# A change to a kernel

A Trainium2 kernel in Tile. Each change is traced through the code before it is run; then its result is given, and at the end why.

## The inputs

From the reference program:

~~~python
D_MODEL = 1024
BATCH = 1
SEQ = 512
DEPTH = 1
DEC_BATCH = 8
DEC_SEQ = 4
PAST_LEN = 4096
PAGE_SIZE = 128
D_CONV = D_MODEL
CONV_K = 31
D_RNN = 5 * D_MODEL // 4
RNN_HEADS = 16
RNN_HEAD_DIM = D_RNN // RNN_HEADS
RNN_CONV_K = 4
RG_C = 8.0
D_FF = 4 * D_MODEL
D_PLE = 256
LN_EPS = 1e-5
DN_ALPHA = (2.0 * DEPTH) ** 0.25
DN_BETA = (8.0 * DEPTH) ** -0.25
OFF_A_VAL = 0
OFF_A_GATE = OFF_A_VAL + D_CONV
OFF_B_X = OFF_A_GATE + D_CONV
OFF_B_GATE = OFF_B_X + D_RNN
OFF_G_A = OFF_B_GATE + D_RNN
OFF_G_B = OFF_G_A + D_MODEL
D_IN = OFF_G_B + D_MODEL
kernel_name = 'conformer_rglru_hybrid_step'
~~~

The reference program's inputs, by name, type and shape:

~~~text
x_prompt: float32 [1, 512, 1024]
x_sample: float32 [8, 4, 1024]
state_conv_a: float32 [1, 8, 30, 1024]
state_conv_b: float32 [1, 8, 3, 1280]
state_h: float32 [1, 8, 1280]
p_prompt: float32 [1, 1, 512, 256]
p_sample: float32 [1, 8, 4, 256]
w_in: float32 [1, 1024, 6656]
w_dw_a: float32 [1, 31, 1024]
b_dw_a: float32 [1, 1024]
ln_a_g: float32 [1, 1024]
ln_a_b: float32 [1, 1024]
w_proj_a: float32 [1, 1024, 1024]
w_dw_b: float32 [1, 4, 1280]
b_dw_b: float32 [1, 1280]
w_rg_a: float32 [1, 16, 80, 80]
b_rg_a: float32 [1, 16, 80]
w_rg_x: float32 [1, 16, 80, 80]
b_rg_x: float32 [1, 16, 80]
rg_lam: float32 [1, 1280]
w_proj_b: float32 [1, 1280, 1024]
w_out: float32 [1, 1024, 1024]
ln1_g: float32 [1, 1024]
ln1_b: float32 [1, 1024]
w_ff1: float32 [1, 1024, 4096]
w_ff2: float32 [1, 4096, 1024]
w_ple_gate: float32 [1, 1024, 1024]
w_ple_proj: float32 [1, 256, 1024]
ln2_g: float32 [1, 1024]
ln2_b: float32 [1, 1024]
~~~

## The kernel

This version passes the check below. Parts that the changes do not touch are left out, as marked.

~~~python
# ... lines 1 to 4 stand in the diff
from concourse import mybir
from concourse.masks import make_identity
from concourse._compat import with_exitstack
F32 = mybir.dt.float32
F32R = mybir.dt.float32r
AF = mybir.ActivationFunctionType
OP = mybir.AluOpType
AX = mybir.AxisListType
P = 128
SEQ, NB, NS = 512, 8, 4
T = SEQ + NB * NS
D, DR, DFF, DPLE = 1024, 1280, 4096, 256
HEADS, HD = 16, 80
CK, RK = 31, 4
# ... lines 19 to 21 left out
HALVES = ((256, 288), (0, 256))
SLOTS = 71
RAW_BUFS = 3
SPLIT_BUFS = 4
LOAD_AHEAD = 4
# ... lines 27 to 41 stand in the diff
RG_MOVES = (((1, 0, 80, 48),),
            ((0, 0, 0, 32), (2, 0, 112, 16)),
            ((1, 48, 0, 64), (3, 0, 64, 64)),
# ... lines 45 to 61 stand in the diff
def tile_hybrid_step(ctx: ExitStack, tc: tile.TileContext, I, O):
    nc = tc.nc
    ctx.enter_context(tc.manual_schedule())
    cpool = ctx.enter_context(tc.tile_pool(name="const", bufs=1))
    apool = ctx.enter_context(tc.tile_pool(name="act", bufs=SLOTS))
    wpool = ctx.enter_context(tc.tile_pool(name="wts", bufs=1))
    ppool = ctx.enter_context(tc.tile_pool(name="psum", bufs=1, space=bass.MemoryType.PSUM))
# ... lines 69 to 77 stand in the diff
        o, n = HALVES[h]
        return ps[:, PB + o:PB + o + n]
# ... lines 80 to 87 stand in the diff
    eps_t = cpool.tile([P, 1], F32, name="eps_t")
    G.memset(eps_t, EPS)
    ones_f = cpool.tile([P, P], F32, name="ones_f")
    G.memset(ones_f, 1.0 / D)
    S.activation(ones, ones_f, AF.Copy)
    specs = []
# ... lines 94 to 118 stand in the diff
    def split_hi():
        j = state["hi"]
        his[j] = parts(j, "hi")
        for t, raw in pieces(j, his[j]):
            S.activation(t, raw, AF.Copy)
        state["hi"] += 1
    def split_lo():
        j = state["lo"]
        if j in stacked:
            hi = his.pop(j)
            rows = slice(64, 96)
            V.tensor_sub(hi[0][rows], raws[j][rows, :specs[j][1]], hi[0][rows].bitcast(F32))
            raws.pop(j)
            splits[j] = (hi, None)
            state["lo"] += 1
            return
        lo, hi = parts(j, "lo"), his.pop(j)
        for (t, raw), th_ in zip(pieces(j, lo), hi):
            V.tensor_sub(t, raw, th_.bitcast(F32))
        raws.pop(j)
        splits[j] = (hi, lo)
        state["lo"] += 1
    def in_buffers(j):
# ... lines 142 to 210 stand in the diff
            w = next_chunk()
            nk = min(4, nkt - k0)
# ... lines 213 to 228 stand in the diff
        nch = nkt // 4
        for h in range(2):
            for j in range(nmt):
                if h == 0 and j % 2 == 0:
                    for _ in range(nch):
                        chunks.append(next_chunk())
                ps = mm_psum(f"psq{state['next']}_{h}_{j}")
# ... lines 236 to 247 stand in the diff
        (lo_eng or V).tensor_sub(lo, src, hi.bitcast(F32))
        return hi, lo
    w_in = I["w_in"][0]
    def plan_a(p):
        plan(w_in, D, 1024 + 256 * p, 1)
        plan(w_in, D, 256 * p, 1)
    def plan_rg(g):
        for gate_ in range(2):
            for part in range(2):
                rg_spec(g, gate_, part)
    PLANS = {"a": plan_a, "x": lambda p: plan(w_in, D, 2048 + 256 * p, 1), "g": lambda p: plan(w_in, D, 3328 + 256 * p, 1),
# ... lines 259 to 262 left out
    AT = {}
    for step in ORDER.split():
        AT[step] = len(specs)
        PLANS[step[0]](int(step[1]))
    RG_AT, PROJ_B, PROJ_A = (AT["r0"], AT["r1"]), AT["p0"], AT["q0"]
    OUT_AT = len(specs)
# ... lines 269 to 276 left out
    for kind, q in ff_order:
        if kind == 1:
            plan(I["w_ff1"][0], D, 1024 * q, 4)
        else:
            for p in range(4):
                for r in range(2):
                    w_spec(I["w_ff2"][0], 1024 * q + 512 * r, 4, 256 * p, 256)
    held.update(range(len(specs) - 4, len(specs)))
    x = []
    x_raw = {}
# ... lines 287 to 293 stand in the diff
    load_x([0])
    load_raw()
    load_x(range(1, 4))
    load_raw()
    load_x(range(4, 8))
    load_raw()
    split_hi()
    split_x([0])
    split_lo()
    split_x(range(1, 4))
    split_hi()
# ... lines 305 to 309 left out
    ctx_a = [apool.tile([P, 2, NB, CK - 1 + NS], F32, tag="act", name=f"ctx_a{j}") for j in range(4)]
# ... lines 311 to 313 left out
    ctx_b = cpool.tile([P, 10, NB, RK - 1 + NS], F32, name="ctx_b")
    c2 = cpool.tile([P, 10], F32, name="c2")
    nc4 = cpool.tile([P, 10], F32, name="nc4")
    hl = cpool.tile([P, 10, 1 + NB], F32, name="hl")
    def A(name, ct):
        j = CK + names_a.index(name)
        return par_a[:, j, ct:ct + 1]
    def R(name, ct, k=0):
        j = R_OFF[name] + k
        return par_r[:, j, ct:ct + 1]
# ... lines 324 to 334 stand in the diff
        for j in range(4):
            S.activation(ctx_a[j][:, :, :, 0:CK - 1],
                         stage[j][:, :2 * NB * (CK - 1)].rearrange("p (c b r) -> p c b r", c=2, r=CK - 1), AF.Copy)
    def param_math():
        lam = par_r[:, R_OFF["rg_lam"], :]
# ... lines 340 to 344 left out
        S.activation(e, al, AF.Exp, scale=-1.0)
        V.tensor_scalar(d, e, 2.0, None, op0=OP.add)
# ... lines 347 to 354 left out
        V.tensor_scalar(nl, nl, 0.0, None, op0=OP.max)
        V.scalar_tensor_tensor(s, s, 2.0, nl, op0=OP.mult, op1=OP.add)
        V.tensor_scalar(c2, s, 4.0, None, op0=OP.mult)
        V.tensor_scalar(nc4, s, -8.0, None, op0=OP.mult)
    class Norm:
        def __init__(self, name, tiles, total):
            self.n, self.t, self.total = name, tiles, total
            self.mu, self.rs = {}, {}
# ... lines 363 to 378 stand in the diff
        def center(self, h, ct):
            if self.v is None:
                self.v = act(self.n + "v")
            d = cols(self.t[ct], h)
            V.tensor_sub(d, d, self.mu[h])
            if ct == 0:
                S.activation(cols(self.v, h), d, AF.Square)
            else:
                if (ct, "sq") not in self.sq:
                    self.sq[ct, "sq"] = act(f"{self.n}sq{ct}")
                S.activation(cols(self.sq[ct, "sq"], h), d, AF.Square)
        def add_sq(self, h, ct):
# ... lines 391 to 398 stand in the diff
            V.reciprocal(cols(self.v, h), cols(self.v, h))
        def norm(self, h, ct, eng=None):
            d = cols(self.t[ct], h)
            (eng or V).tensor_mul(d, d, cols(self.v, h))
    sg, u, ca = [None] * 8, [None] * 8, [None] * 8
    sum_a = [None]
    out_a = {}
    todo = []
    def evac_gate_a(mt, ps, h):
        sg[mt] = act(f"sg{mt}")
        S.activation(sg[mt], tok(ps), AF.Sigmoid)
    def evac_val_a(mt, ps, h):
        u[mt] = act(f"u{mt}")
        V.tensor_mul(u[mt], tok(ps), sg[mt])
# ... lines 413 to 423 stand in the diff
        prod = {}
        def products():
            for t in range(NS):
                if t % 2 == 0:
                    prod[t // 2] = apool.tile([P, NB, 2, CK], F32, tag="act", name=f"prod{ct}_{t}")
                G.tensor_mul(prod[t // 2][:, :, t % 2, :], ctx_a[ct // 2][:, ct % 2, :, t:t + CK],
                             par_a[:, 0:CK, ct].unsqueeze(1).to_broadcast([P, NB, CK]))
        def reduce(t):
            cv = conv_s[:, ct, :].rearrange("p (b t) -> p b t", t=NS)
            V.tensor_reduce(cv[:, :, 2 * t:2 * t + 2], prod[t], op=OP.add, axis=AX.X)
        def first():
            ca[ct] = act(f"ca{ct}")
            S.activation(ca[ct][:, :SEQ], u[ct][:, :SEQ], AF.Identity, scale=wk(CK - 1), bias=A("b_dw_a", ct))
            S.activation(ca[ct][:, SEQ:], conv_s[:, ct, :], AF.Identity, bias=A("b_dw_a", ct))
        def tap(k):
            s = CK - 1 - k
# ... lines 440 to 464 stand in the diff
    load_raw()
    def run_a(p):
        pair(x, 2 * p, evac_gate_a)
        pair(x, 2 * p, evac_val_a)
        if p == 0:
# ... lines 470 to 480 stand in the diff
        G.tensor_copy(ctx_b[:, mt, :, RK - 1:], bx[mt][:, SEQ:].rearrange("p (b t) -> p b t", t=NS))
        G.tensor_copy(tb[:, mt, :], bx[mt][:, SEQ - 3:SEQ])
# ... lines 483 to 494 stand in the diff
        for m, d, r, n in RG_MOVES[ct - b0]:
            k = b0 + m
            if k not in spans:
# ... lines 498 to 513 stand in the diff
                               op0=OP.mult, op1=OP.add)
    def conv_b(ct):
        cb[ct] = act(f"cb{ct}")
        S.activation(cb[ct][:, :SEQ], bx[ct][:, :SEQ], AF.Identity, scale=R("w_dw_b", ct, RK - 1),
                     bias=R("b_dw_b", ct))
    def conv_b_sample(c0):
        ws = R_OFF["w_dw_b"]
        acc_, t = (cpool.tile([P, 2, NB, NS], F32, tag=f"cbs{i}", name=f"cbs{i}_{c0}", bufs=1) for i in range(2))
        for k in range(RK):
            w = par_r[:, ws + k, c0:c0 + 2].unsqueeze(2).unsqueeze(3).to_broadcast([P, 2, NB, NS])
            G.tensor_mul(t if k else acc_, ctx_b[:, c0:c0 + 2, :, k:k + NS], w)
            if k:
                G.tensor_add(acc_, acc_, t)
        for j in range(2):
            G.tensor_scalar(cb[c0 + j][:, SEQ:].rearrange("p (b t) -> p b t", t=NS), acc_[:, j], R("b_dw_b", c0 + j),
# ... lines 529 to 536 stand in the diff
    th, sq, aa, gg = ([None] * 10 for _ in range(4))
    def rg_group(g):
        b0 = 5 * g
        def prod(mt, w, isx):
            ps = mm_psum(f"rg{g}_{mt}_{isx}")
            ct = b0 + mt
            mm(ps, w[0], P * mt, cbs[ct], True, False)
            if mt % 2:
                mm(ps, w[0], 640 + P * (mt // 2), spans[ct], False, True, rows=112)
            else:
                mm(ps, w[1], P * (mt // 2), spans[ct], False, True, rows=96)
# ... lines 548 to 550 left out
            else:
                gg[ct] = act(f"gg{ct}")
                S.activation(gg[ct], tok(ps), AF.Sigmoid, bias=R("b_rg_x", ct))
                G.tensor_mul(gg[ct], gg[ct], cb[ct])
            fill()
        def decay_act(mt):
            ct = b0 + mt
            aa[ct] = act(f"aa{ct}")
            S.activation(aa[ct], th[ct], AF.Exp, scale=nc4[:, ct:ct + 1])
            S.activation(th[ct], th[ct], AF.Tanh, scale=c2[:, ct:ct + 1])
        def roots(mt):
# ... lines 562 to 576 stand in the diff
            def last():
# ... lines 578 to 585 stand in the diff
                lambda: V.tensor_scalar(aa[ct], aa[ct], -1.0, 1.0, op0=OP.mult, op1=OP.add),
                lambda: V.scalar_tensor_tensor(gg[ct], gg[ct], -1.0, sq[ct], op0=OP.mult, op1=OP.mult),
                lambda: V.tensor_mul(t8, a0, par_r[:, R_OFF["state_h"]:R_OFF["state_h"] + NB, ct]),
# ... lines 589 to 663 stand in the diff
        S.activation(sb[mt], tok(ps), AF.Sigmoid)
    def evac_projb(mt, ps, h):
        V.tensor_mul(sb[mt], tok(ps), sb[mt])
# ... lines 667 to 673 stand in the diff
        S.activation(sa[mt], tok(ps), AF.Sigmoid)
    mix = [None] * 8
    p_raw = []
    def load_rest():
# ... lines 678 to 700 stand in the diff
    res = [None] * 8
    sum1 = act("sum1")
    def evac_out(mt, ps, h):
        if res[mt] is None:
            res[mt] = act(f"res{mt}")
        r, st = cols(res[mt], h), cols(sum1, h)
        V.scalar_tensor_tensor(r, cols(x_raw[mt], h), ALPHA, tokh(ps, h), op0=OP.mult, op1=OP.add)
        if mt == 0:
            G.tensor_copy(st, r)
# ... lines 710 to 714 left out
    def center(n, h, cts):
        for ct in cts:
            n.center(h, ct)
            if ct:
                n.add_sq(h, ct - 1)
        if cts[-1] == 7:
            n.add_sq(h, 7)
    def finish1(h, cts, lo_cts):
        for ct in cts:
# ... lines 724 to 727 left out
        for ct in lo_cts:
# ... lines 729 to 773 left out
        V.scalar_tensor_tensor(a, cols(res[mt], h), ALPHA, a, op0=OP.mult, op1=OP.add)
# ... lines 775 to 780 left out
    def evac_ff1(q):
        hid[q] = [None] * 8
        def f(mt, ps, h):
            t = act(f"ff{q}_{mt}")
            S.activation(t, tok(ps), AF.Relu)
            S.activation(t, t, AF.Square)
            hid[q][mt] = split_act(t, f"hid{q}_{mt}")
        return f
    def evac_ff2(mt, ps, h):
        a = acc[mt] if h is None else cols(acc[mt], h)
        V.tensor_add(a, a, tok(ps) if h is None else tokh(ps, h))
    yp = O[0]
    ys = O[1]
    rows = {}
    stats = {}
# ... lines 796 to 802 stand in the diff
        return ps[:P if t < 4 else 32, a:b]
    def row_stats(t, j, ps):
        nr = P if t < 4 else 32
        if t not in stats:
            stats[t] = (cpool.tile([P, 3, 6], F32, tag="bn", name=f"bn{t}", bufs=3),
                        cpool.tile([P, 2], F32, tag="mv", name=f"mv{t}", bufs=3))
        V.bn_stats(stats[t][0][:nr, j, :], ps)
    def row_scale(t, n):
        nr = P if t < 4 else 32
# ... lines 812 to 815 left out
    def row_out(t, j, ps, beside_vector=False):
        nr = P if t < 4 else 32
        mean, scale = stats[t][1][:nr, 0:1], stats[t][1][:nr, 1:2]
        c = slice(512 * j, 512 * j + 512)
        g, b = rows["g"][:nr, c], rows["b"][:nr, c]
        y = act(f"y{t}_{j}")[:nr, :512]
        if beside_vector:
            shift = cpool.tile([P, 1], F32, name=f"shift{t}")
            V.scalar_tensor_tensor(shift[:nr], mean, -1.0, scale, op0=OP.mult, op1=OP.mult)
            S.activation(y, ps, AF.Identity, scale=scale, bias=shift[:nr])
            G.tensor_mul(y, y, g)
            G.tensor_add(y, y, b)
# ... lines 828 to 834 stand in the diff
        for j in range(2):
            row_stats(t, j, parts[j])
        row_scale(t, 2)
        for j in range(2):
            row_out(t, j, parts[j])
    early = {}
    def between3(h, j):
# ... lines 842 to 848 stand in the diff
            for t in (0, 1):
                early[t] = turn(misc_psum(f"ye{t}"), t, range(4), 0)
                row_stats(t, 0, early[t])
    for kind, q in ff_order:
        if kind == 1:
            e = evac_ff1(q)
            for p in range(4):
                pair(x1, 2 * p, e)
        elif q < 3:
# ... lines 858 to 862 left out
    ps = mm_psum("yo01")
# ... lines 864 to 877 left out
def layout(inputs):
    import numpy as np
    n = {k: np.asarray(v) for k, v in inputs.items()}
    def per_channel(names, d):
        rows = np.concatenate([n[k].reshape(-1, d) for k in names])
# ... lines 883 to 903 left out
def unlay(o):
    import numpy as np
    def rows(a, d):
        return np.ascontiguousarray(a.reshape(P, d // P, -1).transpose(2, 1, 0).reshape(-1, d))
    y, ys, ap, bp, h, as_, bs = o
# ... lines 909 to 912 left out
def kernel(**inputs):
# ... lines 914 to 917 left out
    arrays, ins = {}, {}
    for name, a in layout(inputs).items():
        arrays[f"in_{name}_dram"] = a
        ins[name] = nc.dram_tensor(f"in_{name}_dram", a.shape, F32, kind="ExternalInput").ap()
# ... lines 922 to 926 left out
~~~

## The check

Each version is built for the chip and then run in the instruction-level simulator with its race detector on. The run must end, and the outputs must be finite and agree with the reference within bounds. A version can fail by a data race, a semaphore race, a deadlock, NaN or inf, wrong values, a read of memory that it has not written, or a refusal by the build. The simulator fills memory that was never written with NaN and refuses most reads of bytes that still belong to an earlier tile. Tile gives a tile its slot at its first write; tiles of one tag take their slots in the order in which the code first writes them, while other ready work may be reordered; a deadlock over slots is found when the kernel is built.

## Change 1, to the kernel above

~~~diff
--- before.py
+++ after.py
@@ -1,4 +1,4 @@
-import bisect
+from collections import deque
 from contextlib import ExitStack
 import concourse.bass as bass
 import concourse.tile as tile
@@ -27,15 +27,12 @@
 HI_AHEAD = 3
 LO_AHEAD = 2
 LEAD = 1.0
-CONV_FIRST = 18.0
-CONV_STEP = 13.0
+CONV_DUE = 7
+CB_DUE = 1
+LNA_DUE = 2
 RG0_DUE = 8
-DECAY_LATE = ((0, 0), (0, 1))
+ROOTS_AFTER = (0, 1)
 ORDER = "a0 a1 a2 a3 x0 x1 x2 g0 g1 g2 r0 x3 x4 g3 g4 r1 b0 b1 b2 b3 c0 c1 c2 c3 p0 p1 p2 p3 q0 q1 q2 q3"
-LNA = 64
-VARA = 68
-HB_AT = (36.0, 48.0)
-HB_STEP = (0.8, 0.8)
 _PAR_A = ("b_dw_a", "ln_a_g", "ln_a_b", "ln1_g", "ln1_b")
 _PAR_R = ("w_dw_b", "b_dw_b", "b_rg_a", "b_rg_x", "rg_lam", "state_h")
 SPAN = (32, 112, 32, 112, 32)
@@ -45,17 +42,67 @@
             ((2, 16, 0, 16), (4, 0, 96, 32)),
             ((3, 64, 0, 48),))
 RG_COLS = (0, 896, 1280)
-class Timed:
-    def __init__(self, eng):
-        self.eng, self.t = eng, 0.0
+INF = float("inf")
+def tname(x):
+    return x.tensor.name
+def width(ap):
+    n = 1
+    for d in ap.shape[1:]:
+        n *= d
+    return n
+class Clocks:
+    STEP = 0.13
+    SETS = {AF.Sigmoid: 1, AF.Exp: 2, AF.Tanh: 2, AF.Sqrt: 3, AF.Gelu_apprx_tanh: 4}
+    def __init__(self):
+        self.t = dict.fromkeys("TVSGD", 0.0)
+        self.ready, self.used, self.rings = {}, {}, {}
+        self.set = None
+        self.dma = 0.0
+        self.end = 0.0
+    def ring(self, tag, tile_, bufs):
+        r = self.rings.setdefault(tag, [])
+        if len(r) >= bufs:
+            self.used[tname(tile_)] = self.used.get(r[-bufs], 0.0) + self.STEP
+        r.append(tname(tile_))
+    def cost(self, e, name, out, args, kw):
+        n = width(out)
+        if e == "T":
+            return 0.23 if name == "transpose" else n / 2400.0
+        if e == "V":
+            if name == "tensor_reduce":
+                n = width(args[0])
+            rate = {"reciprocal": 6.4, "tensor_copy": 0.55, "tensor_scalar": 0.5, "memset": 0.02}.get(name, 1.04)
+            return (0.02 if name == "memset" else 0.08) + n * rate / 1000.0
+        if e == "S":
+            t = 0.085 + 0.85 * n / 1000.0 + 0.095 * sum(hasattr(kw.get(k), "tensor") for k in ("bias", "scale"))
+            new = self.SETS.get(args[1])
+            if new and new != self.set:
+                self.set = new
+                t += 1.3
+            return t
+        return 0.11 + n * (2.2 if name in ("tensor_mul", "tensor_add") else 1.0) / 1000.0
+    def op(self, e, name, out, args, kw):
+        ins = [a for a in list(args) + list(kw.values()) if hasattr(a, "tensor")]
+        o = tname(out)
+        start = max([self.t[e], self.used.get(o, 0.0) if e != "T" or kw.get("start") or name == "transpose" else 0.0]
+                    + [self.ready.get(tname(a), 0.0) for a in ins])
+        if e == "D":
+            self.t["D"] = start + 0.47
+            self.dma = max(self.dma, start + 1.1) + width(out) * out.shape[0] * 4 / 360e3
+            end = self.dma + 0.9
+        else:
+            end = self.t[e] = start + self.cost(e, name, out, args, kw)
+        self.ready[o] = end + self.STEP
+        for a in ins + [out]:
+            self.used[tname(a)] = max(self.used.get(tname(a), 0.0), end)
+        self.end = max(self.end, end)
+class Engine:
+    def __init__(self, clocks, key, eng):
+        self.clocks, self.key, self.eng = clocks, key, eng
     def __getattr__(self, name):
         fn = getattr(self.eng, name)
         def call(out, *args, **kw):
-            n = 1
-            for d in (args[0] if name == "tensor_reduce" else out).shape[1:]:
-                n *= d
-            rate = {"reciprocal": 6.4, "tensor_copy": 0.55, "tensor_scalar": 0.6, "memset": 0.3}.get(name, 1.04)
-            self.t += (0.02 if name == "memset" else 0.09) + n * rate / 1000.0
+            self.clocks.op(self.key, name, out, args, kw)
             return fn(out, *args, **kw)
         return call
 @with_exitstack
@@ -69,9 +116,13 @@
     def act(name, dt=F32):
         return apool.tile([P, T], dt, tag="act", name=name)
     def mm_psum(name):
-        return ppool.tile([P, 1024], F32, tag="mm", name=name, bufs=3)
+        ps = ppool.tile([P, 1024], F32, tag="mm", name=name, bufs=3)
+        clocks.ring("mm", ps, 3)
+        return ps
     def misc_psum(name):
-        return ppool.tile([P, 512], F32, tag="misc", name=name, bufs=2)
+        ps = ppool.tile([P, 512], F32, tag="misc", name=name, bufs=2)
+        clocks.ring("misc", ps, 2)
+        return ps
     def tok(ps):
         return ps[:, PB:PB + T]
     def tokh(ps, h):
@@ -80,8 +131,9 @@
     def cols(t, h):
         o, n = HALVES[h]
         return t[:, o:o + n]
-    V, S, G = Timed(nc.vector), nc.scalar, nc.gpsimd
-    pe = {"t": 0.0}
+    clocks = Clocks()
+    TE, V, S, G, DMA = (Engine(clocks, k, e) for k, e in
+                        zip("TVSGD", (nc.tensor, nc.vector, nc.scalar, nc.gpsimd, nc.sync)))
     ident = cpool.tile([P, P], F32, name="ident")
     make_identity(nc, ident)
     ones = cpool.tile([P, P], F32R, name="ones")
@@ -94,25 +146,28 @@
     def w_spec(w, row0, nk, col0, ncol):
         src = w[row0:row0 + nk * P, col0:col0 + ncol].rearrange("(k p) m -> p k m", p=P)
         def load(raw):
-            nc.sync.dma_start(raw[:, :nk * ncol].rearrange("p (k m) -> p k m", k=nk), src)
+            DMA.dma_start(raw[:, :nk * ncol].rearrange("p (k m) -> p k m", k=nk), src)
         specs.append((load, nk * ncol))
     def rg_spec(g, gate_, part):
         src = I["w_rg"][g, gate_, :, RG_COLS[part]:RG_COLS[part + 1]]
         n = RG_COLS[part + 1] - RG_COLS[part]
         if part:
             stacked.add(len(specs))
-        specs.append((lambda raw: nc.sync.dma_start(raw[:, :n], src), n))
+        specs.append((lambda raw: DMA.dma_start(raw[:, :n], src), n))
     raws, his, splits, held, fast, stacked = {}, {}, {}, set(), set(), set()
     state = {"next": 0, "loaded": 0, "hi": 0, "lo": 0, "done": 0}
     def load_raw():
         j = state["loaded"]
         raws[j] = wpool.tile([P, 1024], F32, tag="raw", name=f"raw{j}", bufs=RAW_BUFS)
+        clocks.ring("raw", raws[j], RAW_BUFS)
         specs[j][0](raws[j])
         state["loaded"] += 1
     def parts(j, tag):
         if j in held:
             return [act(f"{tag}{j}_{i}", F32R)[:, :512] for i in range(2)]
-        return [wpool.tile([P, 1024], F32R, tag=tag, name=f"{tag}{j}", bufs=SPLIT_BUFS)[:, :specs[j][1]]]
+        t = wpool.tile([P, 1024], F32R, tag=tag, name=f"{tag}{j}", bufs=SPLIT_BUFS)
+        clocks.ring(tag, t, SPLIT_BUFS)
+        return [t[:, :specs[j][1]]]
     def pieces(j, ts):
         w = specs[j][1] // len(ts)
         return [(t, raws[j][:, i * w:i * w + w]) for i, t in enumerate(ts)]
@@ -142,69 +197,109 @@
         return j - sum(1 for k in held if k < j)
     def may_split(j):
         return j in held or in_buffers(j) < in_buffers(state["done"]) + SPLIT_BUFS
-    def advance(i):
-        n = len(specs)
+    def stream(e, i):
         more = 2 if i in fast else 0
-        while state["loaded"] < min(n, i + LOAD_AHEAD + 1 + more):
-            load_raw()
-        while state["hi"] < min(n, i + HI_AHEAD + 1 + more) and may_split(state["hi"]):
-            while state["lo"] <= state["hi"] - RAW_BUFS:
-                split_lo()
-            split_hi()
-        while state["lo"] < min(state["hi"], i + LO_AHEAD + 1 + more):
-            split_lo()
+        if e == "D":
+            j = state["loaded"]
+            if j < len(specs) and j <= i + LOAD_AHEAD + more and j < state["lo"] + RAW_BUFS:
+                return 0.0, load_raw
+        if e == "S":
+            j = state["hi"]
+            if j < state["loaded"] and j <= i + HI_AHEAD + more and may_split(j):
+                return clocks.ready[tname(raws[j])], split_hi
+        if e == "V":
+            j = state["lo"]
+            if j < state["hi"] and j <= i + LO_AHEAD + more:
+                return clocks.ready[tname(his[j][-1])], split_lo
+        return None
     def next_chunk():
         i = state["next"]
+        need(i)
+        while state["lo"] <= i:
+            for e in "DSV":
+                it = stream(e, i)
+                if it:
+                    it[1]()
         state["next"] += 1
-        need(i)
-        for fn in hooks.pop(i, ()):
-            fn()
-        if i:
-            advance(i)
+        fill()
         return splits.pop(i)
     def done(n=1):
         state["done"] += n
-        advance(state["next"] - 1)
+        fill()
     beside = []
-    hooks = {}
-    after = []
     count = [0]
-    def put(order, ready, fn, due=None):
-        bisect.insort(beside, (order, count[0], pe["t"] + ready, order if due is None else due, fn))
+    class Seq:
+        def __init__(self, prio, steps, due):
+            self.prio, self.steps, self.due = prio, deque(steps), INF if due is None else due
+            self.ready, self.last = 0.0, count[0]
+        def when(self):
+            r = self.ready
+            for d in self.steps[0][2:]:
+                r = max(r, d() if callable(d) else clocks.ready.get(tname(d), INF))
+            return r
+        def step(self):
+            clocks.end = 0.0
+            self.steps.popleft()[1]()
+            count[0] += 1
+            self.ready, self.last = clocks.end + clocks.STEP, count[0]
+            if not self.steps:
+                beside.remove(self)
+    def put(prio, steps, due=None):
         count[0] += 1
-    def chain(order, ready, *lists, due=None):
-        for k in range(max(len(q) for q in lists)):
-            for q in lists:
-                if k < len(q):
-                    put(order, ready, q[k], due)
-    def pop(ok):
-        for i, it in enumerate(beside):
-            if ok(it):
-                del beside[i]
-                it[4]()
-                return True
-        return False
+        beside.append(Seq(prio, steps, due))
     def need(chunk):
-        while pop(lambda it: it[3] <= chunk):
-            pass
-    def fill(lead=None):
-        while V.t < pe["t"] + (LEAD if lead is None else lead):
-            if not pop(lambda it: it[2] <= pe["t"]):
-                V.t = pe["t"]
+        while True:
+            q = [it for it in beside if it.due <= chunk]
+            if not q:
                 return
+            it = min(q, key=lambda s_: (s_.when(), s_.prio, s_.last))
+            assert it.when() < INF
+            it.step()
+    def fill():
+        horizon = clocks.t["T"] + LEAD
+        moved = True
+        while moved:
+            moved = False
+            for e in "DSVGT":
+                while clocks.t[e] < horizon:
+                    now = clocks.t[e]
+                    it = stream(e, state["next"] - 1)
+                    if it and it[0] <= now:
+                        it[1]()
+                        moved = True
+                        continue
+                    best = None
+                    for sq_ in beside:
+                        if sq_.steps[0][0] == e:
+                            w = sq_.when()
+                            if w <= now:
+                                k = (0, sq_.prio, sq_.last)
+                            elif w < horizon and e != "T":
+                                k = (1, w, sq_.prio)
+                            else:
+                                continue
+                            if best is None or k < best[0]:
+                                best = (k, sq_.step)
+                    if it and it[0] < horizon and (best is None or (best[0][0] and it[0] <= best[0][1])):
+                        best = (None, it[1])
+                    if best is None:
+                        break
+                    best[1]()
+                    moved = True
+                    if e == "T":
+                        break
     def mm(ps, w, c0, a, start, stop, halves=(0, 1), rows=P):
         passes = ((w[0], a[0]), (w[0], a[1]), (w[1], a[0])) if len(a) > 1 else ((w[0], a[0]),)
         for pi, (ww, aa) in enumerate(passes):
             c = c0 % 512 if len(ww) > 1 else c0
             for h in halves:
-                nc.tensor.matmul(tokh(ps, h), ww[c0 // 512 if len(ww) > 1 else 0][:rows, c:c + P],
+                TE.matmul(tokh(ps, h), ww[c0 // 512 if len(ww) > 1 else 0][:rows, c:c + P],
                                  cols(aa, h)[:rows], start=start and pi == 0, stop=stop and pi == len(passes) - 1)
-                pe["t"] += HALVES[h][1] / 2400.0
     def plan(w, rows, col0, npair):
         for p in range(npair):
             for r in range(0, rows, 4 * P):
                 w_spec(w, r, min(4, (rows - r) // P), col0 + 256 * p, 256)
-    def pair(acts, mt0, evac, between=None, nkt=None):
+    def pair(acts, mt0, evac, nkt=None):
         nkt = nkt or len(acts)
         pss = [mm_psum(f"ps{state['next']}_{j}") for j in range(2)]
         for k0 in range(0, nkt, 4):
@@ -213,16 +308,10 @@
             for j in range(2):
                 for k in range(nk):
                     mm(pss[j], w, k * 256 + j * P, acts[k0 + k], k0 + k == 0, k0 + k == nkt - 1)
-                if between is not None and k0 == 0:
-                    between(j)
-                fill()
+                    fill()
                 if k0 + nk == nkt:
                     evac(mt0 + j, pss[j], None)
             state["done"] += 1
-        fns = after[:]
-        after.clear()
-        for fn in fns:
-            fn()
     def by_halves(acts, mt0, nmt, evac, between=None):
         nkt = len(acts)
         chunks = []
@@ -236,12 +325,22 @@
                 for k in range(nkt):
                     mm(ps, chunks[(j // 2) * nch + k // 4], (k % 4) * 256 + (j % 2) * P, acts[k],
                        k == 0, k == nkt - 1, halves=(h,))
-                fill()
+                    fill()
                 evac(mt0 + j, ps, h)
                 if h == 1 and j % 2:
                     done(nch)
                 if between is not None:
                     between(h, j)
+    def split_later(prio, src, name, done_, due, *deps):
+        hi, lo = [], []
+        def first():
+            hi.append(act(name + "h", F32R))
+            S.activation(hi[0], src, AF.Copy)
+        def second():
+            lo.append(act(name + "l", F32R))
+            V.tensor_sub(lo[0], src, hi[0].bitcast(F32))
+            done_((hi[0], lo[0]))
+        put(prio, [("S", first) + deps, ("V", second)], due)
     def split_act(src, name, hi_eng=None, lo_eng=None):
         hi, lo = act(name + "h", F32R), act(name + "l", F32R)
         S.activation(hi, src, AF.Copy)
@@ -287,7 +386,7 @@
     def load_x(cts):
         for ct in cts:
             x_raw[ct] = act(f"xr{ct}")
-            nc.sync.dma_start(x_raw[ct], I["x"][P * ct:P * ct + P])
+            DMA.dma_start(x_raw[ct], I["x"][P * ct:P * ct + P])
     def split_x(cts):
         for ct in cts:
             x.append(split_act(x_raw.pop(ct), f"x{ct}"))
@@ -324,11 +423,11 @@
     stage = {}
     def load_params():
         for t, n in ((par_a, "par_a"), (par_r, "par_r")):
-            nc.sync.dma_start(t, I[n])
+            DMA.dma_start(t, I[n])
     def load_states():
         for j in range(4):
             stage[j] = act(f"sst{j}")
-            nc.sync.dma_start(stage[j][:, :2 * NB * (CK - 1)].rearrange("p (c r) -> p c r", c=2),
+            DMA.dma_start(stage[j][:, :2 * NB * (CK - 1)].rearrange("p (c r) -> p c r", c=2),
                               I["state_a"][:, 2 * j:2 * j + 2])
     def place_states():
         G.tensor_copy(ctx_b[:, :, :, 0:RK - 1], par_r[:, 0:24, :].rearrange("p (b r) c -> p c b r", r=RK - 1))
@@ -363,16 +462,20 @@
             self.v = None
             self.s2 = None
             self.sq = {}
-        def mean_prep(self, h):
+        def prep_hi(self, src, h):
             if self.s2 is None:
                 self.s2 = (act(self.n + "sh", F32R), act(self.n + "sl", F32R))
-            S.activation(cols(self.s2[0], h), cols(self.total, h), AF.Copy)
-            V.tensor_sub(cols(self.s2[1], h), cols(self.total, h), cols(self.s2[0], h).bitcast(F32))
+            S.activation(cols(self.s2[0], h), cols(src, h), AF.Copy)
+        def prep_lo(self, src, h):
+            V.tensor_sub(cols(self.s2[1], h), cols(src, h), cols(self.s2[0], h).bitcast(F32))
+        def mean_prep(self, h):
+            self.prep_hi(self.total, h)
+            self.prep_lo(self.total, h)
         def _mm(self, pair_, h, nm):
             ps = misc_psum(self.n + nm + str(h))
             o, n = HALVES[h]
             for i in range(2):
-                nc.tensor.matmul(ps[:, :n], ones, cols(pair_[i], h), start=i == 0, stop=i == 1)
+                TE.matmul(ps[:, :n], ones, cols(pair_[i], h), start=i == 0, stop=i == 1)
             return ps[:, :n]
         def mean_mm(self, h):
             self.mu[h] = self._mm(self.s2, h, "mu")
@@ -391,8 +494,8 @@
             if ct:
                 V.tensor_add(cols(self.v, h), cols(self.v, h), cols(self.sq[ct, "sq"], h))
         def var_prep(self, h):
-            S.activation(cols(self.s2[0], h), cols(self.v, h), AF.Copy)
-            V.tensor_sub(cols(self.s2[1], h), cols(self.v, h), cols(self.s2[0], h).bitcast(F32))
+            self.prep_hi(self.v, h)
+            self.prep_lo(self.v, h)
         def var_mm(self, h):
             ps = self._mm(self.s2, h, "va")
             S.activation(cols(self.v, h), ps, AF.Sqrt, bias=eps_t)
@@ -413,11 +516,10 @@
         sg[mt] = None
         G.tensor_copy(st_u[:, mt, :], u[mt][:, SEQ - (CK - 1):SEQ])
         G.tensor_copy(ctx_a[mt // 2][:, mt % 2, :, CK - 1:], u[mt][:, SEQ:].rearrange("p (b t) -> p b t", t=NS))
-        todo.append(lambda: queue_conv_a(mt))
+        todo.append(mt)
         if mt > 1:
             while todo:
-                todo.pop(0)()
-    conv_steps = []
+                queue_conv_a(todo.pop(0))
     def queue_conv_a(ct):
         def wk(k):
             return par_a[:, k, ct:ct + 1]
@@ -440,25 +542,23 @@
             V.scalar_tensor_tensor(ca[ct][:, s:SEQ], u[ct][:, :SEQ - s], wk(k), ca[ct][:, s:SEQ],
                                    op0=OP.mult, op1=OP.add)
         def last():
-            if ct == 0:
+            if sum_a[0] is None:
                 sum_a[0] = act("sum_a")
-                V.tensor_copy(sum_a[0], ca[ct])
+                G.tensor_copy(sum_a[0], ca[ct])
             else:
                 G.tensor_add(sum_a[0], sum_a[0], ca[ct])
-        t = CONV_FIRST + CONV_STEP * (ct // 2)
-        products()
-        chain(6 + 2.2 * ct, 4.0, [lambda t=t: reduce(t) for t in range(2)])
-        conv_steps.append((first, [lambda k=k: tap(k) for k in range(CK - 1)] + [last]))
-        if ct % 2:
-            for f, _ in conv_steps[-2:]:
-                put(t, 9.0, f, LNA)
-            chain(t, 12.0, conv_steps[-2][1], conv_steps[-1][1], due=LNA)
+        turn = lambda: 0.0 if len(summed) >= ct // 2 * 2 - 1 else INF
+        steps = [("G", products, turn), ("V", lambda: reduce(0)), ("V", lambda: reduce(1)), ("S", first)]
+        steps += [("V", lambda k=k: tap(k)) for k in range(CK - 1)]
+        put(3 + 0.1 * (ct // 2), steps + [("G", last)] + [("V", lambda: summed.append(ct))],
+            PROJ_A - CONV_DUE)
+    summed = []
     conv_s = cpool.tile([P, 8, NB * NS], F32, name="conv_s")
     st_u = cpool.tile([P, 8, CK - 1], F32, name="st_u")
     def store_a():
-        nc.sync.dma_start(O[2], st_u)
+        DMA.dma_start(O[2], st_u)
         for j in range(4):
-            nc.sync.dma_start(O[5][:, 2 * j:2 * j + 2], ctx_a[j])
+            DMA.dma_start(O[5][:, 2 * j:2 * j + 2], ctx_a[j])
     load_params()
     load_raw()
     load_states()
@@ -470,11 +570,10 @@
             place_states()
             param_math()
             while todo:
-                todo.pop(0)()
+                queue_conv_a(todo.pop(0))
         if p == 3:
-            put(AT["a3"] + 6, 8.0, store_a)
+            put(5, [("D", store_a, st_u, *ctx_a)])
     bx, cb, cbs, gate, hb = [None] * 10, [None] * 10, [None] * 10, [None] * 10, [None] * 10
-    conv_b_steps, conv_b_due = [], []
     def evac_bx(mt, ps, h):
         bx[mt] = act(f"bx{mt}")
         S.activation(bx[mt], tok(ps), AF.Copy)
@@ -483,12 +582,10 @@
         conv_b(mt)
         if mt % 2:
             conv_b_sample(mt - 1)
-        dl = RG_AT[mt // 5] - (4 if mt % 5 < 3 else 2) - (2 if mt < 5 else 0)
-        conv_b_steps.append([lambda k=k: conv_tap_b(mt, k) for k in range(RK - 1)]
-                            + [lambda: put(dl + 2, 1.5, lambda: split_cb(mt))])
-        if mt % 2:
-            chain(min(dl, conv_b_due[-1]), 2.5, conv_b_steps[-2], conv_b_steps[-1])
-        conv_b_due.append(dl)
+            for ct in (mt - 1, mt):
+                put(1 + 0.01 * ct, [("V", lambda k=k, ct=ct: conv_tap_b(ct, k)) for k in range(RK - 1)]
+                    + [("S", lambda ct=ct: split_hi_cb(ct), cb[ct]), ("V", lambda ct=ct: split_lo_cb(ct)),
+                       ("D", lambda ct=ct: move_rows(ct))], RG_AT[ct // 5] - CB_DUE)
     spans = {}
     def move_rows(ct):
         b0 = ct // 5 * 5
@@ -498,16 +595,12 @@
                 spans[k] = tuple(act(f"span{k}_{i}", F32R) for i in range(1 if SPAN[m] == 32 else 2))
             to = [(0, 0), (1, 0)] if len(spans[k]) > 1 else [(0, 0), (0, 32), (0, 64)]
             for i, (t, o) in enumerate(to):
-                nc.sync.dma_start(spans[k][t][o + d:o + d + n].bitcast(F32), cbs[ct][i % 2][r:r + n].bitcast(F32))
-    def split_cb(ct):
-        hi = act(f"cb{ct}h", F32R)
-        S.activation(hi, cb[ct], AF.Copy)
-        def rest():
-            lo = act(f"cb{ct}l", F32R)
-            V.tensor_sub(lo, cb[ct], hi.bitcast(F32))
-            cbs[ct] = (hi, lo)
-            move_rows(ct)
-        put(RG_AT[ct // 5] - 1, 1.0, rest)
+                DMA.dma_start(spans[k][t][o + d:o + d + n].bitcast(F32), cbs[ct][i % 2][r:r + n].bitcast(F32))
+    def split_hi_cb(ct):
+        cbs[ct] = (act(f"cb{ct}h", F32R), act(f"cb{ct}l", F32R))
+        S.activation(cbs[ct][0], cb[ct], AF.Copy)
+    def split_lo_cb(ct):
+        V.tensor_sub(cbs[ct][1], cb[ct], cbs[ct][0].bitcast(F32))
     def conv_tap_b(ct, k):
         s = RK - 1 - k
         V.scalar_tensor_tensor(cb[ct][:, s:SEQ], bx[ct][:, :SEQ - s], par_r[:, R_OFF["w_dw_b"] + k, ct:ct + 1], cb[ct][:, s:SEQ],
@@ -529,8 +622,8 @@
                             None, op0=OP.add)
     tb = cpool.tile([P, 10, RK - 1], F32, name="tb")
     def store_b():
-        nc.sync.dma_start(O[3], tb)
-        nc.sync.dma_start(O[6], ctx_b)
+        DMA.dma_start(O[3], tb)
+        DMA.dma_start(O[6], ctx_b)
     def evac_bgate(mt, ps, h):
         gate[mt] = act(f"gate{mt}")
         S.activation(gate[mt], tok(ps), AF.Gelu_apprx_tanh)
@@ -562,15 +655,7 @@
             ct = b0 + mt
             sq[ct] = act(f"sq{ct}")
             S.activation(sq[ct], th[ct], AF.Sqrt)
-        def finish(ct, dl, due):
-            hi = act(f"hb{ct}h", F32R)
-            S.activation(hi, gate[ct], AF.Copy)
-            def rest():
-                lo = act(f"hb{ct}l", F32R)
-                V.tensor_sub(lo, gate[ct], hi.bitcast(F32))
-                hb[ct] = (hi, lo)
-            put(dl, 1.0, rest, due)
-        def scan(mt, dl, due):
+        def scan(mt):
             ct = b0 + mt
             t8 = cpool.tile([P, NB], F32, tag="t8", name=f"t8_{ct}", bufs=2)
             a0 = aa[ct][:, SEQ::NS]
@@ -578,8 +663,13 @@
                 V.tensor_tensor_scan(sq[ct], aa[ct], gg[ct], 0.0, op0=OP.mult, op1=OP.add)
                 G.tensor_copy(hl[:, ct, :], sq[ct][:, SEQ - 1::NS])
                 G.tensor_mul(gate[ct], gate[ct], sq[ct])
-                put(dl, 3.0, lambda: finish(ct, dl, due), due)
-            return [
+            def part(p):
+                if p == 0:
+                    hb[ct] = (act(f"hb{ct}h", F32R), act(f"hb{ct}l", F32R))
+                    S.activation(hb[ct][0], gate[ct], AF.Copy)
+                else:
+                    V.tensor_sub(hb[ct][1], gate[ct], hb[ct][0].bitcast(F32))
+            fns = [
                 lambda: V.scalar_tensor_tensor(aa[ct], aa[ct], 1.0, th[ct], op0=OP.add, op1=OP.mult),
                 lambda: V.scalar_tensor_tensor(sq[ct], aa[ct], -2.0, sq[ct], op0=OP.add, op1=OP.mult),
                 lambda: V.memset(sq[ct][:, 0:1], -1.0),
@@ -589,75 +679,67 @@
                 lambda: V.tensor_add(gg[ct][:, SEQ::NS], gg[ct][:, SEQ::NS], t8),
                 lambda: V.memset(a0, 0.0),
                 last]
+            due = PROJ_B + ct // 4 if g else RG_AT[1] + RG0_DUE
+            put(2 + 0.01 * ct, [("V", f, aa[ct], sq[ct], gg[ct]) for f in fns]
+                + [("S", lambda: part(0)), ("V", lambda: part(1))], due)
         for isx in (1, 0):
             w = [next_chunk(), next_chunk()]
             for mt in range(5):
                 prod(mt, w, isx)
                 if mt > 2:
                     done()
-        seq = [None] * DECAY_LATE[g][0] + [lambda: [decay_act(mt) for mt in range(5)]] + [None] * DECAY_LATE[g][1] + [
-            lambda: [roots(mt) for mt in range(5)], lambda: scans(g, scan)]
-        def run(q):
-            while q:
-                fn = q.pop(0)
-                if fn is None:
-                    after.append(lambda: run(q))
-                    return
-                fn()
-        run(seq)
-    def scans(g, scan):
-        for mts in ((0, 1), (2, 3), (4,)):
-            b0 = 5 * g
-            dl = HB_AT[g] + mts[0] * HB_STEP[g]
-            due = PROJ_B + (b0 + mts[0]) // 4 if g else RG_AT[1] + RG0_DUE
-            chain(dl, 11.0 + 0.5 * mts[0], *[scan(mt, dl, due) for mt in mts], due=due)
+        def all_decays():
+            for mt in range(5):
+                decay_act(mt)
+        def all_roots():
+            for mt in range(5):
+                roots(mt)
+            for mt in range(5):
+                scan(mt)
+        put(1.9, [("S", all_decays, th[b0 + 4]), ("S", all_roots, lambda: 0.0)],
+            PROJ_B - 1 if g else RG_AT[1] + RG0_DUE)
     def run_x(p):
         pair(x, 2 * p, evac_bx)
         if p == 4:
-            put(AT["x4"] + 4, 6.0, store_b)
+            put(5, [("D", store_b, tb, ctx_b)])
     lna = Norm("lna", ca, None)
     cas = [None] * 8
-    def lna_center():
-        lna.total = None
-        seq = [(h, ct) for ct in range(8) for h in range(2)]
-        for i, (h, ct) in enumerate(seq):
-            put(LNA + 1 + 0.05 * i, 1.5, lambda h=h, ct=ct: lna.center(h, ct), LNA + 1.2 + 0.15 * i)
-            if i:
-                put(LNA + 1.02 + 0.05 * i, 1.5, lambda h=seq[i - 1][0], ct=seq[i - 1][1]: lna.add_sq(h, ct),
-                    LNA + 1.2 + 0.15 * i)
-        put(LNA + 2, 1.5, lambda: lna.add_sq(1, 7), VARA - 0.5)
     def lna_out(ct):
-        V.tensor_mul(ca[ct], ca[ct], lna.v)
-        y, s = act(f"lay{ct}"), act(f"las{ct}")
-        S.activation(y, ca[ct], AF.Identity, scale=A("ln_a_g", ct), bias=A("ln_a_b", ct))
-        S.activation(s, y, AF.Sigmoid)
-        G.tensor_mul(y, y, s)
-        def hi_part():
-            hi = act(f"cas{ct}h", F32R)
-            S.activation(hi, y, AF.Copy)
-            def rest():
-                lo = act(f"cas{ct}l", F32R)
-                V.tensor_sub(lo, y, hi.bitcast(F32))
-                cas[ct] = (hi, lo)
-            put(PROJ_A - 0.2 + 0.02 * ct, 1.5, rest, PROJ_A + ct // 4)
-        put(PROJ_A - 0.5 + 0.02 * ct, 3.5, hi_part, PROJ_A - 0.5 + ct // 4)
-    def lna_mean():
-        lna.total = sum_a[0]
+        y, s = [], []
+        def act_part():
+            y.append(act(f"lay{ct}"))
+            s.append(act(f"las{ct}"))
+            S.activation(y[0], ca[ct], AF.Identity, scale=A("ln_a_g", ct), bias=A("ln_a_b", ct))
+            S.activation(s[0], y[0], AF.Sigmoid)
+            G.tensor_mul(y[0], y[0], s[0])
+        def part(p):
+            if p == 0:
+                cas[ct] = (act(f"cas{ct}h", F32R), act(f"cas{ct}l", F32R))
+                S.activation(cas[ct][0], y[0], AF.Copy)
+            else:
+                V.tensor_sub(cas[ct][1], y[0], cas[ct][0].bitcast(F32))
+        put(0.3 + 0.01 * ct, [("V", lambda: V.tensor_mul(ca[ct], ca[ct], lna.v)), ("S", act_part),
+                              ("S", lambda: part(0)), ("V", lambda: part(1))], PROJ_A + ct // 4)
+    def lna_steps():
+        def start():
+            lna.total = sum_a[0]
+        def prep(f, h):
+            return [("S", lambda: lna.prep_hi(f(), h)), ("V", lambda: lna.prep_lo(f(), h))]
+        steps = [("V", start, lambda: 0.0 if len(summed) == 8 else INF)]
         for h in range(2):
-            lna.mean_prep(h)
-    def lna_mean_mm():
+            steps += prep(lambda: lna.total, h)
+        steps += [("T", lambda: lna.mean_mm(0)), ("T", lambda: lna.mean_mm(1))]
+        seq_ = [(h, ct) for ct in range(8) for h in range(2)]
+        for i, (h, ct) in enumerate(seq_):
+            steps.append(("V", lambda h=h, ct=ct: lna.center(h, ct)))
+            if i > 1:
+                steps.append(("V", lambda i=i: lna.add_sq(*seq_[i - 2])))
+        steps += [("V", lambda: lna.add_sq(0, 7)), ("V", lambda: lna.add_sq(1, 7))]
         for h in range(2):
-            lna.mean_mm(h)
-        lna_center()
-    def lna_var():
-        for h in range(2):
-            lna.var_prep(h)
-    def lna_var_mm():
-        for h in range(2):
-            lna.var_mm(h)
-        for ct in range(8):
-            put(VARA + 1 + 0.02 * ct, 5.0, lambda ct=ct: lna_out(ct), PROJ_A - 0.8 + ct // 4)
-    hooks.update({LNA: [lna_mean], LNA + 1: [lna_mean_mm], VARA: [lna_var], VARA + 1: [lna_var_mm]})
+            steps += prep(lambda: lna.v, h)
+        steps += [("T", lambda: lna.var_mm(0)), ("T", lambda: lna.var_mm(1))]
+        put(0.2, steps + [("V", lambda: [lna_out(ct) for ct in range(8)])], PROJ_A - LNA_DUE)
+    lna_steps()
     sb = [None] * 8
     def evac_gb(mt, ps, h):
         sb[mt] = act(f"sb{mt}")
@@ -667,7 +749,7 @@
     def run_p(p):
         pair(hb, 2 * p, evac_projb, nkt=10)
         if p == 3:
-            nc.sync.dma_start(O[4], hl)
+            DMA.dma_start(O[4], hl)
     sa = [None] * 8
     def evac_ga(mt, ps, h):
         sa[mt] = act(f"sa{mt}")
@@ -678,23 +760,20 @@
         load_x(range(8))
         for t in range(2):
             p_raw.append(act(f"pr{t}"))
-            nc.sync.dma_start(p_raw[t], I["p"][P * t:P * t + P])
-    hooks[PROJ_A + 2] = [load_rest]
+            DMA.dma_start(p_raw[t], I["p"][P * t:P * t + P])
     def evac_proja(mt, ps, h):
         V.tensor_mul(sa[mt], tok(ps), sa[mt])
         (G if mt < 6 else V).tensor_add(sa[mt], sa[mt], sb[mt])
-        def hi_part():
-            hi = act(f"mix{mt}h", F32R)
-            S.activation(hi, sa[mt], AF.Copy)
-            def rest():
-                lo = act(f"mix{mt}l", F32R)
-                V.tensor_sub(lo, sa[mt], hi.bitcast(F32))
-                mix[mt] = (hi, lo)
-            put(OUT_AT + mt // 4 - 0.5, 0.6, rest)
-        put(OUT_AT + mt // 4 - 0.7, 1.5, hi_part)
+        def keep(parts_):
+            mix[mt] = parts_
+        split_later(0.4 + 0.01 * mt, sa[mt], f"mix{mt}", keep, OUT_AT + mt // 4, sa[mt])
+    def run_q(p):
+        pair(cas, 2 * p, evac_proja, nkt=8)
+        if p == 0:
+            load_rest()
     runs = {"a": run_a, "x": run_x, "g": lambda p: pair(x, 2 * p, evac_bgate), "r": rg_group,
             "b": lambda p: pair(x, 2 * p, evac_gb), "c": lambda p: pair(x, 2 * p, evac_ga), "p": run_p,
-            "q": lambda p: pair(cas, 2 * p, evac_proja, nkt=8)}
+            "q": run_q}
     for step in ORDER.split():
         runs[step[0]](int(step[1]))
     hb = cas = ca = None
@@ -796,7 +875,7 @@
     def turn(ps, t, cts, c0):
         nr = P if t < 4 else 32
         for ct in cts:
-            nc.tensor.transpose(ps[:nr, c0 + P * (ct % 4):c0 + P * (ct % 4) + P],
+            TE.transpose(ps[:nr, c0 + P * (ct % 4):c0 + P * (ct % 4) + P],
                                 acc[ct][:, P * t:P * t + nr], ident)
         return ps[:nr, c0:c0 + 512]
     def span(ps, t, a, b):
@@ -828,7 +907,7 @@
         else:
             V.scalar_tensor_tensor(y, ps, mean, g, op0=OP.subtract, op1=OP.mult)
             V.scalar_tensor_tensor(y, y, scale, b, op0=OP.mult, op1=OP.add)
-        nc.sync.dma_start((yp[P * t:P * t + P] if t < 4 else ys)[:, c], y)
+        DMA.dma_start((yp[P * t:P * t + P] if t < 4 else ys)[:, c], y)
     def tile_out(t):
         ps = mm_psum(f"yo{t}")
         parts = [turn(ps, t, range(4 * j, 4 * j + 4), 512 * j) for j in range(2)]
@@ -842,7 +921,7 @@
         if h == 1 and j == 0:
             for nm in ("g", "b"):
                 rows[nm] = wpool.tile([P, D], F32, tag="raw", name=f"rows_{nm}", bufs=RAW_BUFS)
-                nc.sync.dma_start(rows[nm], I["ln2_" + nm].to_broadcast([P, D]))
+                DMA.dma_start(rows[nm], I["ln2_" + nm].to_broadcast([P, D]))
         if h == 1 and j in (1, 3, 5):
             tile_out((4, 2, 3)[j // 2])
         if h == 1 and j == 4:
~~~

### Trace

1. The diff, in order:
   - Imports: `bisect` becomes `deque`.
   - Constants: fixed chunk times go; `CONV_DUE=7`, `CB_DUE=1`, `LNA_DUE=2` come in. `SLOTS=71`, `RAW_BUFS=3`, `SPLIT_BUFS=4` stay.
   - `Clocks`/`Engine` wrap five queues and forward each call; they emit nothing of their own.
   - Psum helpers and weight buffers: only `ring` bookkeeping is added.
   - `advance` becomes `stream`; `put`/`chain` become `Seq`; `fill` now emits work for D, S, V, G and T.
   - `pair`: `fill()` per k, `between` gone. `by_halves`: `fill()` per k.
   - Norm: `prep_hi`/`prep_lo` split out, using tag act.
   - Conv a, conv b, recurrence, lna and mix become `Seq`s with due chunks.
   - Loads and stores go through `DMA`; `load_rest` moves behind q0.

2. Chunk numbers.
   - a takes 4 each, 16 in all. x0-x2 reach 22 and g0-g2 reach 28, so r0 = 28 with 4 chunks.
   - x3, x4 and g3, g4 take 32..39, so r1 = 40. b starts at 44 and c at 52.
   - p0 = 60 with 3 chunks each (10 k-tiles as 4, 4, 2). q0 = 72, and OUT_AT = 80.

3. Can `while state["lo"] <= i` in `next_chunk` spin for ever?
   - D needs `j < state["lo"] + RAW_BUFS`: with lo = i it may load i..i+2.
   - S needs `may_split(i)`, that is i < done+4 for unheld chunks. `pair` has one chunk open and rg two, so it holds.
   - V needs lo < hi. Each pass moves something, so it ends. `by_halves` keeps several chunks open, and the `held` lines that cover it are partly left out; the condition `may_split` is not altered.

4. Raw ring. raw3 is loaded only once lo is at least 1, so both readers of raw0 (`split_hi`, `split_lo`) are already issued. The middle trip (raw30 needs lo 28) is alike. The wait for a slot always points backwards.

5. rg `done()` at mt 3: w[0] is still read by `prod(4)`.
   - For r0: next = 30, done becomes 29, so S may split chunk 32 into w[0]'s slot, issued before prod(4). Does that close a cycle?
   - S waits for PE's prod(4). prod(4) needs `cbs[4]`, spans[4] and the mm slot of mt 1, whose evacuation S received earlier. None stands behind the split.
   - The new T steps could close it: an lna matmul put on PE before prod(4) but needing a later S op. Their first step requires `len(summed) == 8`. By r1 (chunk 40, about 215 us of matmul) the 240 taps at about 0.65 us, plus the splits, conv b and evacuations on V, are not through. The order in rg is thus free of a cycle.

6. Conv b: are operands produced before use?
   - `evac_bx` runs `conv_b` (S writes 0:SEQ) and at odd mt `conv_b_sample` (G writes SEQ:), then puts three taps, hi, lo and moves for both channels.
   - `split_hi_cb` sets the tuple before lo is written, but the due is RG_AT-1 = 27 or 39. `need` at that chunk empties the whole Seq, move_rows included, before chunk 28 or 40.
   - ct 5 comes from x2 and may be split early; its due is 39. No reader runs ahead.
   - All partial span rows are filled by the same `RG_MOVES` loop as before.

7. Decays and scans.
   - `all_decays` depends on th[b0+4], the last th written. `all_roots` follows in the same Seq and puts the scans.
   - `need` rebuilds q each time round, so scans born inside it are seen. For g=0 the due is 48. For g=1 it is 60+ct//4: ct 5..7 at 61, ct 8, 9 at 62, matching k0 = 4 and 8 in `pair(hb, nkt=10)`.
   - Gates 0..4 come from g0-g2, 5..9 from g2-g4, all before their group. Lambdas bind ct through the function scope of `scan`, not the loop.

8. Conv a and `turn`.
   - ct 0, 1 need summed ≥ -1; 2, 3 need ≥ 1; 4, 5 need ≥ 3; 6, 7 need ≥ 5. Could `assert it.when() < INF` fire in `need(65)`? The minimum is taken, and an earlier pair always has a finite entry.
   - LNA is due at 70, after conv's 65, so its INF has gone by then.
   - Order: products, two reduces, first, taps k=0..29, then G's sum. `sum_a` is created by whichever channel finishes first; each channel is added once.
   - ctx_a is placed by `place_states()` before `todo` is emptied for mt 0, 1; later channels come after it.

9. lna.
   - `start` sets total, then hi/lo and two matmuls into each of two misc tiles, the tag's two slots. Sixteen centers read them, and only then does `var_mm` take new ones.
   - add_sq: i=2 adds seq_[0] = (0,0), a no-op. i=15 adds seq_[13] = (1,6). The tail adds (0,7) and (1,7). Each is added once.
   - cas is due at 72+ct//4, equal to the chunk that reads it. `hb = cas = ca = None` comes after all q steps, when these Seqs are empty.

10. PSUM legality. T steps may fall between matmuls of an open mm group, but they write a misc tile. The PSUM page clears bits only over the written bank and quadrants, so the open sums keep their bits. No new operand puts G or DMA on PSUM.

11. mix: due 80+mt//4. `by_halves` takes chunks 80 and 81 before its first matmul, so all eight exist. The stores with due INF wait only on data already written. D has idle time below the horizon over dozens of later fills, so they are emitted.

12. Act slots, the real hazard, since splits now happen as soon as their data is ready.
   - Before r0: x 16, cb 6, gate 6, cbs 12, spans 7+2, and the a part of about 13 to 19 (u+ca 10, sum 1, prod 0-4, ctx up to 4). That is 62 to 68, plus one gg at a time.
   - Before r1: x 16, early hb 10, cb 5, gate 5, cbs 10, spans 7 make 53; with 13 to 17 it is 66 to 70, and gg adds one while its cb is released.
   - After r1: x 16, gate 5, hb 10, and gg, th, aa, sq 20 make 51, plus at most 17.
   - End of c: x 16, hb 20, sb 8, sa 8 make 52, plus at most 17 unless lna has already turned ca into 16 cas. V's load (about 300 us against PE's 320) makes that unlikely.
   - In p, x's 16 are free again. Against 71 this fits on the expected order, with small slack. The exact count depends on the clock order and on lines left out.

13. The wrappers take `out` first; the printed calls all pass it so. Whether left-out lines use `between`, `after` or `hooks` cannot be seen.

14. Weighing. No data, PSUM or order fault was found. The remaining risk is first a slot deadlock found at build (step 12), then the PE/S cycle of step 5. The riskiest new access is the read of `cbs`/`spans` by rg matmuls after deferred splits and moves, closed by `RG_AT[ct // 5] - CB_DUE` with `need(i)`. The forecast is a pass.

Verdict before the run: it passes the check (chance of passing: 67 in 100).

### Result

The version deadlocked.

~~~text
DeadlockException: Deadlock detected!
Tile cb9h_2755 (needed by I-2757, InstActivation from kernel.py::106) is waiting for a slot of tag 'act' of pool 'act' (bufs=71); all of that tag's slots are held by aa0_2301, aa1_2304, aa2_2307, aa3_2310, aa4_2313, ca0_616, ca1_631, ca2_1306, ca3_1358, ca4_2546, ca5_2587, cb5_1700, cb5h_1826, cb5l_1827, cb6_2398, cb6h_2584, cb6l_2585, cb7_2430, cb7h_2658, cb7l_2659, cb8_2554, cb8h_2726, cb8l_2727, cb9_2595, ctx_a3_146, gate0_1804, gate1_1837, gate2_1947, gate3_1978, gate4_2076, gate5_2106, gate6_2711, gate7_2745, gg0_2121, gg1_2141, gg2_2156, gg3_2173, gg4_2189, span5_0_2650, span6_0_1877, sp [cut]
If the tiles on a line above must be live at the same time, raise bufs= for their tag or give some of them another tag.
  line 1002, in kernel: with tile.TileContext(nc) as tc:
~~~

## Trying a fix

At `cb9h` all 71 slots of `act` are held, in a cut list. It shows aa0-4, gg0-4 and gate0-7 but no hb: group 0's scans are unfinished. Beside them stand cb5-9 and eight split halves for cb5-8. The printed part without spans is 38; x's 16, likely seven spans, `sum_a`, u4-u7 and sq0-4 would make 71. Step 12 counted ten early hb there instead. Conv b's priority 1 precedes the scans' 2, its split no longer waits for a late chunk, and `RG0_DUE = 8` leaves the scans optional until 48; V work behind `cb9l` cannot free slots. A repair can finish group 0 before group 1's splits. Gating the split does so; the scans then need due 39, or `need(39)` would assert on INF.

~~~diff
--- before.py
+++ after.py
@@ -31,5 +31,5 @@
 CB_DUE = 1
 LNA_DUE = 2
-RG0_DUE = 8
+RG0_DUE = -1
 ROOTS_AFTER = (0, 1)
 ORDER = "a0 a1 a2 a3 x0 x1 x2 g0 g1 g2 r0 x3 x4 g3 g4 r1 b0 b1 b2 b3 c0 c1 c2 c3 p0 p1 p2 p3 q0 q1 q2 q3"
@@ -585,5 +585,6 @@
             for ct in (mt - 1, mt):
                 put(1 + 0.01 * ct, [("V", lambda k=k, ct=ct: conv_tap_b(ct, k)) for k in range(RK - 1)]
-                    + [("S", lambda ct=ct: split_hi_cb(ct), cb[ct]), ("V", lambda ct=ct: split_lo_cb(ct)),
+                    + [("S", lambda ct=ct: split_hi_cb(ct), cb[ct],
+                        lambda ct=ct: 0.0 if ct < 5 or all(hb[:5]) else INF), ("V", lambda ct=ct: split_lo_cb(ct)),
                        ("D", lambda ct=ct: move_rows(ct))], RG_AT[ct // 5] - CB_DUE)
     spans = {}
~~~

Group 1's 17 halves and spans now start after aa, gg and sq of group 0 have had their last uses. Before r1 that leaves x 16, hb 10, gates 5, cb, cbs and spans 22: 53, plus about 12 to 15 for conv a, below 71. `need(39)` finds decays, roots and scans finite, so its assert holds. The remaining risk is the count after r1, when gg, th, aa, sq and sb meet conv a with little slack. Chance of passing: 66 in 100.

The patched version passed the check.

The pass confirms that gating the splits on `hb` and drawing group 0's due to 39 cures the fault for the check; it was not run on a chip. The splits lose their overlap with group 0's scans, and no run shows that the gate must wait for all five. The holders past the cut, that is the other spans and the sq, `sum_a`, u and x tiles, were guessed. "no longer waits for a late chunk" is wrong: `put(dl + 2, ...)` gave the split a place in the order, a short ready time and a due, but no earliest chunk.

## Why change 1 failed

The deciding rule is the check's: tiles of one tag take slots in code order, and the builder finds the deadlock. Before the change, `fill` took ready work in sorted order: `HB_AT` and `HB_STEP` gave group 0's scans 36, 37.6 and 39.2, while `dl + 2` gave the splits 38 for channels 5 to 7 and 40 for 8 and 9. Among ready work, the scans of channels 0 to 3 thus came before all of these splits, and channel 4's before the last two. `need` could still pass over them by their due of 48, so the order alone is no proof; that version's pass shows that its slots sufficed. After the change, priority 1 puts the splits before the scans.

On a chip. The build stops while the instructions are being ordered, so no program exists and nothing reaches a chip.

The trace in hindsight. Steps 12 and 14 named the right kind of failure, but the count in step 12 came out below the limit. Its count before r1 reads "x 16, early hb 10, cb 5, gate 5, cbs 10, spans 7 make 53", which assumes that group 0 has already been reduced. Step 7 had the due of 48 and step 6 the due of 39, but neither compared them, nor the priorities.

Unfinished, group 0 holds 20 tiles in place of ten, gates included. That gives 63, and with the trace's own 13 to 17 tiles of the a part, 76 to 80. Taking off `cb9h`, `cb9l` and two gates not yet written leaves 72 to 76, a nominal count still over 71. The "After r1" line rests partly on the same assumption, though the patched version passed it.

To carry over. When a change alters the order in which sequences allocate tiles, count the slots with every unfinished sequence still holding its tiles at the moment a competing sequence with a smaller priority number or an earlier due allocates; do not assume that the later-due work is done. A count over the limit is a deadlock only when the uses that would free the slots stand behind the allocation that waits.
